# A change to a kernel

A Trainium2 kernel in raw Bass. Each change is traced through the code before it is run; then its result is given, and at the end why.

## The inputs

From the reference program:

~~~python
D_MODEL = 1024
BATCH = 1
SEQ = 512
DEPTH = 1
GRID_W = 64
CTX_LEN = 256
GLA_HEADS = 4
GLA_DK = 64
GLA_DV = 128
GLA_KEY = GLA_HEADS * GLA_DK
GLA_VAL = GLA_HEADS * GLA_DV
GLA_RANK = 16
GLA_CHUNK = 64
GATE_NORMALIZER = 16.0
POOL_WINDOWS = (2, 4, 8, 16)
POOL_GROUPS = 4
POOL_CH = 128
POOL_WIDTH = POOL_GROUPS * POOL_CH
N_BRANCHES = 2
N_EXPERTS = 16
D_EXPERT = 1024
EC_CAPACITY = 2
EPS = 1e-6
CTX_COLS = (GLA_KEY, GLA_VAL, GLA_RANK, GLA_RANK)
N_CTX_COLS = GLA_KEY + GLA_VAL + 2 * GLA_RANK
ALL_COLS = (N_CTX_COLS, GLA_KEY, GLA_VAL, POOL_WIDTH, N_BRANCHES * D_MODEL)
D_IN = N_CTX_COLS + GLA_KEY + GLA_VAL + POOL_WIDTH + N_BRANCHES * D_MODEL
DEPTH_2 = 2
HEAD_DIM = 64
ROPE_THETA = 10000.0
NORM_EPS = 1e-6
QUERY_BLOCK = 128
N_MEM = 256
SWA_HEADS = 8
SWA_KV_HEADS = 2
SWA_WINDOW = 128
NSA_HEADS = 8
NSA_KV_GROUPS = 2
NSA_CMP_BLOCK = 32
NSA_CMP_STRIDE = 16
NSA_SEL_BLOCK = 64
NSA_N_SEL = 16
NSA_WINDOW = 512
NSA_FORCE_BONUS = 1e4
MLA_HEADS = 8
N_BRANCH = 3
def setup_inputs(seed=0):
    out = dict(first_inputs(seed))
    for name, value in second_inputs(seed + 1).items():
        if name != "x":
            out[name + "_2"] = value
    return out
def setup_inputs(seed=0):
    import zlib
    import numpy as np
    out = dict(_drawn_inputs(seed))
    spreads = {}
    factors = {'ctx': 2.72,
     'c_ctx': 3.761,
     'norm1_g': 6.382,
     'norm2_g': 7.023,
     'b_decay': 6.935,
     'gla_norm_g': 8.0,
     'swa_sinks_2': 5.187,
     'nsa_pe_k_2': 8.0,
     'nsa_pe_v_2': 2.712,
     'mla_q_norm_2': 4.65,
     'mla_kv_norm_2': 2.802,
     'norm_xattn_2': 3.425}
    for name, (base, spread) in spreads.items():
        noise = np.random.default_rng([zlib.crc32(name.encode()), seed]).standard_normal(out[name].shape)
        drawn = base * np.exp(spread * noise) if base else spread * noise
        out[name] = jnp.asarray(drawn.astype(out[name].dtype))
    for name, factor in factors.items():
        out[name] = (out[name] * factor).astype(out[name].dtype)
    return out
~~~

## The kernel

This version passes the check below. Parts that the changes do not touch are left out, as marked.

~~~python
from collections import namedtuple
from contextlib import ExitStack
import concourse.bass as bass
from concourse import mybir
import numpy as np
F32 = mybir.dt.float32
I32 = mybir.dt.int32
U32 = mybir.dt.uint32
ALU = mybir.AluOpType
ACT = mybir.ActivationFunctionType
AX = mybir.AxisListType
P = 128
T, D, CTX, MEM = 512, 1024, 256, 256
# ... lines 14 to 26 left out
MASKED = -1e30
# ... lines 28 to 39 left out
SLOTS_ONE, SLOTS_EXPERT, SLOTS_LAYER = slots_of(TILES_ONE), TILES_EXPERT // SLOT, slots_of(TILES_LAYER)
SLOTS_MEM = TILES_MEM // SLOT
MEM_PAIRS = (1, 2, 3, 4)
EXPERT = [entry for pair in range(E // 2) for step in range(6)
# ... lines 44 to 51 left out
def ring_places():
# ... lines 53 to 57 left out
    last, before, count, used = {}, [], [], {}
    for s, p in enumerate(place):
        before.append(last.get(p))
        last[p] = s
        used[p] = used.get(p, 0) + 1
        count.append(used[p])
# ... lines 64 to 99 left out
MLA = {tile: i for i, tile in enumerate(MLA_TILES)}
# ... lines 101 to 108 left out
    for key, nk in ([(("m", 0), KD), ("rms_2", KD), ("rms_f1", KD)]
                    + [((name, l), nk) for l in range(LAYERS)
                       for name, nk in (("mix", KD), ("q", 3), ("kv", 2), ("x", KD), ("f", KD))
                       if l or name != "mix"]
                    + [("final", KD)]):
        out[key] = (len(out), squares, adds, nk)
        squares, adds = squares + nk, adds + nk - 2
    return out
NORMS = norm_table()
def columns(parts):
    at, n = {}, 0
    for name, width in parts:
        at[name] = (n, width)
        n += width
    return at, n
CST, N_CST = columns([("ident", P), ("ones", P), ("recent", P), ("causal", P),
                      ("cmp_add", TT * CB), ("freq", 1), ("freqM", 1),
                      ("sign", 1), ("signM", 1), ("eps", 1), ("eps2", 1)])
CS1, N_CS1 = columns([("maskf", P), ("maskb", P), ("scan", 768)])
CSE, N_CSE = columns([("iota", CAP), ("cidx", 1), ("pairsel", 8 * P)])
PR1, N_PR1 = columns([("ada_b", 48), ("g1", 8), ("g2", 8), ("b_decay", 4), ("gn", 1), ("pool_scale", 4),
                      ("gf", 8), ("gfinal", 8), ("wup", 512), ("wrouter", 256), ("stack", 16), ("poolw", 512), ("c2", 16),
                      ("gm0", 8), ("gm1", 8), ("gmem0", 8), ("gmem1", 8)])
PR2, N_PR2 = columns([("norm_mix", 8), ("norm_x", 8), ("norm_mem", 8), ("norm_ffn", 8), ("qn", 3), ("kvn", 2),
                      ("sinks", 8), ("pek", 16), ("pev", 16), ("w2k", P), ("w2v", P)])
def constants():
    c = np.zeros((P, N_CST), np.float32)
    r = np.arange(P)
    def put(arr, at, name, v):
        o, w = at[name]
        arr[:, o:o + w] = v
    put(c, CST, "ident", np.eye(P))
    put(c, CST, "ones", 1.0)
    put(c, CST, "causal", np.where(r[None, :] <= r[:, None], 0.0, MASKED))
    put(c, CST, "recent", np.where(r[None, :] > r[:, None], 0.0, MASKED))
    t = np.arange(T).reshape(TT, P)
    ok = (16 * np.arange(NCMP)[None, None, :] + 31) <= t[:, :, None]
    add = np.full((TT, P, CB), MASKED / 10, np.float32)
    add[:, :, 0:NCMP] = np.where(ok, 0.0, MASKED)
    put(c, CST, "cmp_add", add.transpose(1, 0, 2).reshape(P, -1))
    f = (np.float32(10000.0) ** (-np.arange(32, dtype=np.float32) / np.float32(32))).astype(np.float32)
    put(c, CST, "freq", f[r % 32][:, None])
    f = (np.float32(10000.0) ** (-np.arange(16, dtype=np.float32) / np.float32(16))).astype(np.float32)
    put(c, CST, "freqM", f[r % 16][:, None])
    put(c, CST, "sign", np.where(r % 64 < 32, -1.0, 1.0)[:, None])
    put(c, CST, "signM", np.where(r % 32 < 16, -1.0, 1.0)[:, None])
    put(c, CST, "eps", EPS)
    put(c, CST, "eps2", EPS * EPS)
    c1 = np.zeros((P, N_CS1), np.float32)
    same = (r[:, None] // CHUNK) == (r[None, :] // CHUNK)
    put(c1, CS1, "maskf", same & (r[:, None] <= r[None, :]))
    put(c1, CS1, "maskb", same & (r[:, None] >= r[None, :]))
    put(c1, CS1, "scan", (np.arange(768) % CHUNK != 0)[None, :])
    ce = np.zeros((P, N_CSE), np.float32)
    put(ce, CSE, "iota", np.arange(CAP)[None, :])
    put(ce, CSE, "cidx", (r % CAP)[:, None])
    sel = np.zeros((P, 8, P), np.float32)
# ... lines 166 to 168 left out
    put(ce, CSE, "pairsel", sel.reshape(P, -1))
    inv = np.zeros((4, ROWS, COLS), np.float32)
    for i, w in enumerate(WINDOWS):
        n = [np.clip(np.arange(m) + w // 2, 0, m) - np.clip(np.arange(m) - w // 2, 0, m) for m in (ROWS, COLS)]
        inv[i] = 1.0 / (n[0][:, None] * n[1][None, :])
    return c, c1, ce, np.ascontiguousarray(np.broadcast_to(inv.reshape(1, -1), (P, 4 * T)))
def two_blocks(nc, stream, xT_d, ctxT_d, memT_d, pos_d, cst_d, cs1_d, cse_d, inv_d, pr1_d, pr2_d, out_d):
    ctx = ExitStack()
    with ctx:
# ... lines 178 to 184 left out
        cst = sb("cst", [P, N_CST])
# ... lines 186 to 192 left out
        bank = ctx.enter_context(nc.psum_tensor("bank", [P, 8, 512], F32))
# ... lines 194 to 274 left out
        more = arena[:, ARENA - MORE * SLOT * P:ARENA].rearrange("p (s c) -> p s c", s=MORE)
# ... lines 276 to 341 left out
        def c_(name):
            o, w = CST[name]
            return cst[:, o:o + w]
        def p1(name, i=None):
            o, w = PR1[name]
            return pr1[:, o:o + w] if i is None else pr1[:, o + i:o + i + 1]
        def p2(name, i=None):
            o, w = PR2[name]
            return pr2[:, o:o + w] if i is None else pr2[:, o + i:o + i + 1]
# ... lines 351 to 354 left out
        slot_read = sem("slot_read")
# ... lines 356 to 434 left out
                return self.first[name] + t
            def bank(self, n):
                return bank[:, self.fixed.get(n, BANK0 + (self.base + n + self.shift) % BANKS), :]
            def wait_made(self, eng, n):
                eng.wait_ge(self.made_sem, self.base + n + 1)
            def wait_taken(self, eng, n):
                eng.wait_ge(self.taken_sem, self.base + n + 1)
        def units():
            out = []
            def pair(sec, qt, nk, kind, qk, values, outs, first=True, final=True, sink=None, gate=None, end=False, joins=False):
                nb = nk // P
                u, j = (out[-1], 1) if joins else (None, 0)
                pv = [(outs[i][0], outs[i][1], values[i][b], i, slice(nk * j + P * b, nk * j + P * b + P),
                       first and b == 0, final and b == nb - 1)
                      for b, i in ([(b, i) for b in range(nb) for i in range(2)] if sec < 3 else
                                   [(b, i) for i in range(2) for b in range(nb)])]
                s = [[(i, slice(nk * j, nk * j + nk), q, k, part is qk[0] and j == 0, part is qk[-1]) for i, (q, k) in enumerate(part)]
                     for part in qk]
                if joins:
                    u["subs"], u["nb"], u["end"] = 2, 2 * nb, end
                    u["s"] = [a + b for a, b in zip(u["s"], s)]
                    u["gate"] = u["gate"] and u["gate"] + [gate]
                    u["pv"] += pv
                    return
                out.append(dict(sec=sec, qt=qt, nk=nk, nb=nb, subs=1, kind=kind, sink=sink, gate=gate and [gate], end=end,
                                s=s, pv=pv))
            half = [slice(64 * g, 64 * g + 64) for g in range(2)]
            for qt in reversed(range(TT)):
                now = slice(P * qt, P * qt + P)
                k0 = max(0, qt - 1)
                for t in range(4):
                    pair(0, qt, P * (qt + 1 - k0), "window",
                         [[(Q[r, t, now], K[r, 0, P * k0:P * (qt + 1)]) for r in half]],
                         [[vtok[:, j, r] for j in range(k0, qt + 1)] for r in half],
                         [(r, slice(P * t, P * t + P)) for r in half], sink=t, end=t == 3)
            for qt in reversed(range(TT)):
                now = slice(P * qt, P * qt + P)
                last = qt == TT - 1
                def compressed():
                    out.append(dict(sec=1, qt=qt, nk=4 * CB, nb=1, subs=1, kind="cmp", sink=None, gate=None, end=last,
                                    s=[[(g, slice(CB * t, CB * t + CB), Q[half[g], t, now], kcmp[half[g], :], True, True)
                                        for t in range(4) for g in range(2)]],
                                    pv=[(half[g], slice(P * t, P * t + P), vcmp[:, t, half[g]], g, slice(0, P),
# ... lines 478 to 480 left out
                for t in range(4):
                    for branch in (1, 2):
                        pair(1, qt, P * (qt + 1), "causal",
                             [[(Q[r, 4 + t, now], K[r, branch - 1, 0:P * (qt + 1)]) for r in half]],
                             [[vtok[:, j, P * branch + r.start:P * branch + r.stop] for j in range(qt + 1)] for r in half],
                             [(r, slice(P * t, P * t + P)) for r in half],
# ... lines 487 to 491 left out
            for qt in reversed(range(TT)):
                now = slice(P * qt, P * qt + P)
                for t in (0, 1, 2, 3) if qt >= 2 else (0, 2, 1, 3):
                    pair(2, qt, P * (qt + 1), "causal",
                         [[(Q[r, t, now], K[r, t, 0:P * (qt + 1)]) for r in half],
                          [(Q[r, 4 + t // 2, now], K[r, 4, 0:P * (qt + 1)])
                           for r in (slice(32 * (t % 2), 32 * (t % 2) + 32), slice(64 + 32 * (t % 2), 96 + 32 * (t % 2)))]],
                         [[vmla[:, j, 64 * hh:64 * hh + 64] for j in range(qt + 1)] for hh in (2 * t, 2 * t + 1)],
                         [(r, slice(P * t, P * t + P)) for r in half], end=t == 3, joins=t >= 2 and qt < 2)
            for qt in range(TT):
                now = slice(P * qt, P * qt + P)
                for t in range(2):
                    pair(3, qt, MEM, "full", [[(Q[:, hh, now], K[:, hh, 0:MEM]) for hh in (2 * t, 2 * t + 1)]],
                         [[vmla[:, j, P * hh:P * hh + P] for j in range(2)] for hh in (2 * t, 2 * t + 1)],
                         [(slice(0, P), slice(P * hh, P * hh + P)) for hh in (2 * t, 2 * t + 1)], end=t == 1, joins=t == 1)
            for i, u in enumerate(out):
                u["s"] = [entry for part in u["s"] for entry in part]
                u["n"] = i
                u["og"] = 4 * u["sec"] + (TT - 1 - u["qt"] if u["sec"] < 3 else u["qt"])
# ... lines 511 to 513 left out
        SECTION = [[u for u in UNITS if u["sec"] == s] for s in range(4)]
        kv_d = [nc.dram_tensor(f"memory_kv{l}", (P, 2048), F32, kind="Internal").ap() for l in range(LAYERS)]
        block = ctx.enter_context(nc.Block())
        @block.sync
        def _(sp):
            def wait_free(s):
# ... lines 520 to 525 left out
                kind, q, k = EXPERT[s - SLOTS_ONE]
                if kind == "memory":
                    sp.wait_ge(kvb_made, 2 * q + 2)
                elif k < 7:
# ... lines 530 to 534 left out
            for s in range(SLOTS):
                if BEFORE[s] is not None:
                    wait_free(BEFORE[s])
                elif PLACE[s] >= RING + MORE:
                    sp.wait_ge(h2k_made, 2 * TT)
                elif s >= RING:
# ... lines 541 to 543 left out
        def _(pe):
# ... lines 545 to 573 left out
            def mm(out, lhsT, rhs, start, stop, loose=False, free=True):
                ins = pe.matmul(out, lhsT, rhs, start=start, stop=stop, skip_group_check=loose)
                if W.owed and free and not stop:
                    ins.then_inc(slot_read, W.owed)
                    W.owed = 0
                return ins
# ... lines 580 to 583 left out
            def gemm(n, rhs, nk, width=T, m=P, normed=None):
                b = begin(n)
                for k in range(nk):
                    if normed is not None:
                        pe.wait_ge(normed[0], normed[1] + k + 1)
                    ins = mm(b[0:m, 0:width], W.tile(), rhs(k), k == 0, k == nk - 1)
                ins.then_inc(N[0].made_sem, 1)
                W.done()
            def token_part(n, quads, lhs, ks, width):
                for k in ks:
                    ins = mm(N[0].bank(n)[:, 0:width], lhs(k), quads[k][:, 0:width], k == 0, k == len(quads) - 1)
                if ks[-1] == len(quads) - 1:
                    ins.then_inc(N[0].made_sem, 1)
            def gemm_tok(n0, lhs, count, nk, width):
                quads = [W.tile(4) for _ in range(nk)]
                for m in range(count):
                    b = begin(n0 + m)
                    for k in range(nk):
                        ins = mm(b[:, 0:width], lhs(k, m), quads[k][:, 0:width], k == 0, k == nk - 1)
                    ins.then_inc(N[0].made_sem, 1)
                W.done()
            def ms_sum(key, width=T):
# ... lines 606 to 610 left out
                mm(bank[:, MS_BANK, 0:width], c_("ones"), sq[:, 0, 0:width], True, False, free=False)
                pe.wait_ge(squared, sq0 + nk)
                mm(bank[:, MS_BANK, 0:width], c_("ones"), sq[:, 1, 0:width], False, True).then_inc(ms_made, 1)
            def product(b, lhs, rhs, count, first, told, after=None):
                for k in range(count):
                    ins = mm(b[:, 0:H2], lhs(k), rhs(k), first and k == 0, k == count - 1, loose=True)
                    if after is not None:
# ... lines 618 to 629 left out
            def merge(e):
                xfold, gate_sums, branch_sums, _, ofold, oq, _, _ = parts[min(e, 1)]
                for i in range(4):
# ... lines 633 to 649 left out
                    elif e:
# ... lines 651 to 660 left out
                    elif i == 0:
# ... lines 662 to 904 left out
            for g in range(4):
                b = begin(n1("poolw", g))
                pe.wait_ge(pooled, g + 1)
                mm(b, pr1[:, pwo + P * g:pwo + P * (g + 1)], pT[:, g, :], True, True).then_inc(made1, 1)
# ... lines 909 to 922 left out
            def part(n, ks):
                for k in ks:
                    ins = mm(N[0].bank(n), W.tile(), xh(k), k == 0, k == KD - 1)
# ... lines 926 to 928 left out
            for i in range(11):
                for dr in range(2):
                    b = begin(kv_no(i, dr))
                    c = i if dr == 0 else (3 - i if i < 4 else 15 - i)
                    r = slice(64 * (c % 2), 64 * (c % 2) + 64)
                    for hh in range(4):
                        half = slice(64 * (hh % 2), 64 * (hh % 2) + 64)
                        ins = mm(b[half, P * (hh // 2):P * (hh // 2) + P],
                                 kdT[c // 8][r, c // 2 % 4, 2 * dr + hh // 2, half],
                                 vall[r, c // 2, P * hh:P * hh + P], True, True, loose=True)
                    ins.then_inc(made1, 1)
                part(n1("pm6" if i < 6 else "g0", 0), ((0, 1), (2, 3), (4,), (5,), (6,), (7,), (0,), (1,), (2,), (3,), (4,))[i])
# ... lines 941 to 944 left out
            def scores(s):
                pr, m = s // 4, s % 4
                banks = [begin(n1(f"s{s}", i)) for i in range(2)]
                for dr in range(2):
                    for i in range(2):
                        o = 256 * (s % 2) + P * dr
                        ins = mm(banks[i][:, o:o + P], km[64 * i:64 * i + 64, 2 * dr + pr, P * m:P * (m + 1)],
                                 qm[64 * i:64 * i + 64, 2 * dr + pr, P * m:P * (m + 1)], True, True, loose=True)
                ins.then_inc(made1, 2)
            def intra(s):
                pr, m = s // 4, s % 4
                pe.wait_ge(masked, s + 1)
                for dr in range(2):
                    for i in range(2):
                        hh = 2 * pr + i
                        ins = mm(bank[:, hh, P * m:P * (m + 1)], vall[:, 2 + m, P * hh:P * (hh + 1)], pmask[s % 2][:, i, dr, :],
                                 m == 0 and dr == 0, False, loose=True, free=False)
                ins.then_inc(intra_done, 1)
                for dr in range(2):
                    for c in (2 * m, 2 * m + 1):
                        at = 4 + c if dr == 0 else 11 - c
                        for i in range(2):
                            r = slice(64 * i, 64 * i + 64)
                            ins = mm(bank[:, 2 * pr + i, CHUNK * c:CHUNK * (c + 1)], SS[r, 2 * dr + pr, at, :],
                                     qe[r, 2 * dr + pr, CHUNK * c:CHUNK * (c + 1)], False,
                                     m == 3 and dr == 1 and c == 7, loose=True, free=False)
                if m == 3:
                    ins.then_inc(heads_done, 2)
            def head_sum(hh):
# ... lines 974 to 976 left out
                mm(bank[:, MS_BANK, :], c_("ones"), osq[:, hh, :], True, True).then_inc(o_summed, 1)
            for s in range(9):
# ... lines 979 to 982 left out
                if s in (0, 1):
                    part(n1("g0"), ((5, 6), (7,))[s])
                elif s < 8:
                    if s % 2 == 0:
                        begin(n1(f"g{s // 2}"))
                    part(n1(f"g{s // 2}"), range(4 * (s % 2), 4 * (s % 2) + 4))
# ... lines 989 to 991 left out
            part(n1("pm7", 0), range(4))
            head_sum(2)
            part(n1("pm7", 0), range(4, 8))
# ... lines 995 to 1003 left out
            for j in range(4):
                for k in range(KD):
                    if j == 0 and k == 4:
                        ms_sum("rms_2")
                    ins = mm(bank[:, j, 0:MEM], W.tile(), mem0[:, k, :], k == 0, k == KD - 1)
# ... lines 1009 to 1012 left out
            for k in range(KD):
                group = slice(32 * (k % 4), 32 * (k % 4) + 32)
                ins = mm(bank[group, MS_BANK, :], pr1[:, wro + 32 * k:wro + 32 * k + 32], h[:, k, :], k < 4, k >= 4, loose=True)
# ... lines 1016 to 1018 left out
            for m in range(TT):
                ins = mm(b[:, E * m:E * m + E], tmp[:, P * m:P * m + P], p1("stack"), True, True)
# ... lines 1021 to 1023 left out
            for m in range(TT):
                ins = pe.transpose(b[0:E, P * m:P * m + P], aff[:, 2, m, :], c_("ident"))
            ins.then_inc(made1, 1)
            for m in range(TT):
                for half in range(2):
# ... lines 1029 to 1033 left out
                    for k in range(4):
                        ins = pe.transpose(bank[:, 2 + i % 3, P * k:P * k + P], h[:, 4 * half + k, P * m:P * m + P], c_("ident"))
                    ins.then_inc(h2k_made, 1)
            quads = [W.tile(4) for _ in range(KD)]
            for m in range(2):
                pe.wait_ge(kv_taken, m + 1)
                for k in range(KD):
                    ins = mm(bank[:, m, :], mem0[:, k, P * m:P * m + P], quads[k], k == 0, k == KD - 1)
# ... lines 1042 to 1045 left out
            for m in range(TT):
                ins = pe.transpose(b[:, E * m:E * m + E], slot[:, P * m:P * m + P], c_("ident")[0:E, 0:E])
            ins.then_inc(made1, 1)
            so = CSE["pairsel"][0]
            def gather(pair):
                if pair:
                    pe.wait_ge(silu_made, 2 * pair)
                for half in range(2):
                    for k in range(4):
                        for m in range(TT):
                            if pair == 0 and half == 0 and k == 0:
                                pe.wait_ge(sel_ready, m + 1)
                            ins = mm(bank[:, half, P * k:P * k + P], h2k[:, m, 512 * half + P * k:512 * half + P * k + P],
                                     selx[:, m, 2 * pair:2 * pair + 2, :].rearrange("p e c -> p (e c)"),
                                     m == 0, m == TT - 1, loose=True)
                    ins.then_inc(xs_made, 1)
            def choose(pair):
                if pair:
                    pe.wait_ge(spread_taken, 8 * pair)
                for i, src in enumerate((slot, affT)):
                    mm(bank[:, 4 + i, :], cse[0:E, so + P * pair:so + P * pair + P], src, True, True
                       ).then_inc(selw_in, 1)
            def spread(pair, behind=None):
                pe.wait_ge(y_taken, 2 * pair + 2)
                pe.wait_ge(selw_made, pair + 1)
                for t in range(8):
                    if t >= 2:
                        pe.wait_ge(spread_taken, 8 * pair + t - 1)
                    mm(bank[:, 4 + t % 2, :], yexp[:, pair % 2, P * t:P * t + P], selw[:, pair % 2, :], True, True
                       ).then_inc(spread_made, 1)
                    if behind is not None and t:
                        behind(t - 1)
            def square_sum(t):
                pe.wait_ge(both_squared, t + 1)
                mm(bank[:, 0, :], c_("ones"), sq[:, t % 2, :], t == 0, t == KD - 1, free=False).then_inc(both_summed, 1)
            def both(b, lhs, told):
                for k in range(8):
                    for j in range(2):
                        ins = mm(b[64 * j:64 * j + 64, :], lhs(k)[:, 64 * j:64 * j + 64], W.tile(4),
# ... lines 1085 to 1087 left out
            def memory_chunk(j):
                if j == 0:
                    pe.wait_ge(hmb_made, KD)
                if j < 2:
                    for i in range(2):
                        for k in range(KD):
                            ins = mm(bank[:, 6, MEM * i:MEM * i + MEM], W.tile(), hmb[:, k, :], k == 0, k == KD - 1,
                                     loose=True, free=False)
                        ins.then_inc(kvb_made, 1)
                else:
                    ws = [W.tile(2) for _ in range(KD)]
                    for m in range(2):
                        for k in range(KD):
                            ins = mm(bank[:, 6, 256 * m:256 * m + 256], hmb[:, k, P * m:P * m + P], ws[k], k == 0, k == KD - 1,
                                     loose=True, free=False)
# ... lines 1103 to 1109 left out
            for pair in range(E // 2):
# ... lines 1111 to 1126 left out
                for half in range(2):
                    pe.wait_ge(a_ready, pair * 2 + (half + 1))
                    for k in range(4):
                        ins = pe.transpose(bank[:, 4 + half, P * k:P * k + P],
                                           acts[:, P * (4 * half + k):P * (4 * half + k) + P], c_("ident"))
# ... lines 1132 to 1144 left out
            for l in range(LAYERS):
                N[0] = Numbers(LAYS[l][0], made2, taken2, LAY_BASE[l], LAY_SHIFT[l], LAY_FIXED)
                no = N[0].no
                ub = l * N_UNITS
                def attend(sec, ready=None, values=None, behind=None):
                    us = SECTION[sec]
                    for s in range(len(us) + 3):
                        if s < len(us):
                            u = us[s]
                            n = ub + u["n"]
                            if ready is not None:
                                ready(s)
                            if n >= 2:
# ... lines 1158 to 1163 stand in the diff
                            n = ub + u["n"]
                            pe.wait_ge(scaled, n + 1)
                            if n >= 1:
                                pe.wait_ge(turned_out, n)
                            for side in range(2):
                                for b in range(u["nb"]):
                                    if sec == 3:
                                        ins = pe.transpose(bank[:, 4 + side, P * b:P * b + P],
                                                           probs[:, n % 3, side, P * b:P * b + P], c_("ident"))
                                        continue
                                    at = 64 * (u["nb"] * side + b)
                                    for i, r in enumerate((slice(0, 64), slice(64, P))):
                                        ins = pe.transpose(bank[:, 4 + i, at:at + 64],
                                                           probs[r, n % 3, side, P * b:P * b + P], c_("ident")[r, r])
                            ins.then_inc(turned, 1)
                        if s >= 3:
# ... lines 1180 to 1183 left out
                            if values is not None:
# ... lines 1185 to 1187 left out
                            for part, cols, v, side, block_, start, stop in u["pv"]:
                                at = 64 * (u["nb"] * side + block_.start // P)
                                ins = mm(bank[part, 6 + og % 2, cols], v, probsT[:, n % 2, side, block_] if sec == 3
                                         else probsT[:, n % 2, :, at:at + 64], start, stop, loose=True)
                            ins.then_inc(pv_made, 1)
                        if behind is not None:
                            behind(s)
                        if sec < 3 and s == len(us):
                            merge_head(1 + 3 * l + sec)
# ... lines 1197 to 1231 left out
                for m in range(16):
                    w = W.tile()
                    for i, r in enumerate((slice(0, 64), slice(64, P))):
                        ins = mm(b[r, 0:2 * NCMP], w[:, r], cmpb[i][:, m, :, :], m == 0, m == 15, loose=True)
# ... lines 1236 to 1240 left out
                for g, r in enumerate((slice(0, 64), slice(64, P))):
                    ins = mm(bank[r, 1, 0:CB], p2("w2k")[0:64, 0:64], cmp_hid[0:64, g, :], True, True, loose=True)
                ins.then_inc(cmp_made, 1)
                for g in range(2):
                    ins = mm(bank[:, 2, 64 * g:64 * g + 64], cmp_hid4[64:P, g, :, :].rearrange("p t c -> p (t c)"),
                             p2("w2v")[64:P, 64:P], True, True, loose=True)
# ... lines 1247 to 1256 left out
                def b_behind(s):
# ... lines 1258 to 1260 left out
                    if s < 3:
                        for k in ((0, 1, 2), (3, 4, 5), (6, 7))[s]:
                            ins = mm(N[0].bank(n), W.tile(), xh(k), k == 0, k == KD - 1)
# ... lines 1264 to 1276 left out
                def mla_tile(kind, i):
                    n = no("mla", MLA[kind, i])
                    if kind == "key":
# ... lines 1280 to 1282 left out
                for kind, i in MLA_TILES[0:8]:
                    mla_tile(kind, i)
# ... lines 1285 to 1291 left out
                def mla_taken(kind, i):
                    N[0].wait_taken(pe, no("mla", MLA[kind, i]))
# ... lines 1294 to 1339 left out
        def _(act):
            act.dma_start(pr1, pr1_d).then_inc(loaded_pr1, 16)
            act.dma_start(x[:, :, :], xT_d).then_inc(loaded_x, 16)
            act.dma_start(cst[:, :], cst_d).then_inc(loaded_cst, 16)
            def norm_squares(key, src, width=T, ready=None, tiles=None):
                i, sq0, add0, nk = NORMS[key]
                for k in range(nk) if tiles is None else tiles:
                    if ready is not None:
# ... lines 1348 to 1351 left out
            def norm_root(key, slot_, features, width=T):
                i = NORMS[key][0]
                act.wait_ge(ms_made, i + 1)
                act.activation(rstd[:, slot_, 0:width], bank[:, MS_BANK, 0:width], ACT.Ln, bias=c_("eps"),
# ... lines 1356 to 1370 left out
            for i, (src, width) in enumerate(((x, T), (hc, CTX))):
# ... lines 1372 to 1380 left out
                act.activation(rstd[:, i, 0:width], bank[:, 3 + i, 0:width], ACT.Ln, bias=c_("eps"), scale=1.0 / D)
# ... lines 1382 to 1531 left out
            for l in range(LAYERS):
# ... lines 1533 to 1535 left out
                def attend(sec, between=None):
                    us = SECTION[sec]
                    for s in range(len(us) + 3):
                        if s < len(us):
# ... lines 1540 to 1545 left out
                            else:
# ... lines 1547 to 1549 left out
                                for i in range(2 * u["subs"]):
                                    side, j = divmod(i, u["subs"])
# ... lines 1552 to 1705 left out
        def _(dve):
# ... lines 1707 to 1709 left out
            def take(N, n, out, src=None, m=P, width=512):
                N.wait_made(dve, n)
                dve.tensor_copy(out, N.bank(n)[0:m, 0:width] if src is None else src).then_inc(N.taken_sem, 1)
# ... lines 1713 to 2025 left out
            def out_round(e2, r):
# ... lines 2027 to 2040 left out
                for g in range(2):
                    dve.wait_ge(oprod_made, 14 * q + g + 1)
                    if e2 == 0:
                        for u in range(2):
                            t = 4 * r + 2 * u + g
                            ins = dve.scalar_tensor_tensor(out=xo_[:, r, u, g, :, :],
                                                           in0=bank[:, one[g], 0:H2].rearrange("p (v t) -> p v t", v=1)
                                                           .to_broadcast([P, 2, H2]), scalar=mods[:, 16 + t, 0:1],
                                                           in1=xo_[:, r, u, g, :, :], op0=ALU.mult, op1=ALU.add)
                    else:
                        ins = dve.tensor_tensor(xo_[:, r, :, g, :, :], xo_[:, r, :, g, :, :],
                                                bank[:, one[g], 0:H2].rearrange("p (u v t) -> p u v t", u=1, v=1)
                                                .to_broadcast([P, 2, 2, H2]), ALU.add)
# ... lines 2054 to 2121 left out
            dve.tensor_tensor(aff[:, 0, :, :], lg, stat[:, 0, :].rearrange("p (m o) -> p m o", o=1)
                              .to_broadcast([P, TT, E]), ALU.subtract).then_inc(taken1, 1)
# ... lines 2124 to 2129 left out
            dve.tensor_tensor(aff[:, 2, :, :], aff[:, 1, :, :], stat[:, 1, :].rearrange("p (m o) -> p m o", o=1)
                              .to_broadcast([P, TT, E]), ALU.mult).then_inc(aff_made, 1)
# ... lines 2132 to 2153 left out
            for m in range(TT):
                dve.tensor_tensor(selx[:, m, :, :],
                                  slot_tok[:, m, :].rearrange("p (e c) -> p e c", c=1).to_broadcast([P, E, CAP]),
                                  ce_("iota").rearrange("p (e c) -> p e c", e=1).to_broadcast([P, E, CAP]),
# ... lines 2158 to 2162 left out
            TWO_PI = 2 * np.pi
            MAGIC = 12582912.0
            C1 = 6.28125
            C2 = float(np.float32(np.floor((TWO_PI - C1) * 2.0 ** 21) / 2.0 ** 21))
            C3 = float(np.float32(TWO_PI - C1 - C2))
            def angles(i):
                s_, c_t, f, sg_ = ((h[:, 1, :], h[:, 0, :], "freq", "sign"),
                                   (h[:, 3, :], h[:, 2, :], "freqM", "signM"))[i]
                dve.tensor_scalar(s_, posf, c_(f), None, ALU.mult)
# ... lines 2172 to 2181 left out
                dve.tensor_scalar(s_, s_, c_(sg_), None, ALU.mult)
# ... lines 2183 to 2226 left out
            for l in range(LAYERS):
# ... lines 2228 to 2232 left out
                def turned_tile(name, j, out, cos_, sin_, factor=1.0, low=0, raw=None):
# ... lines 2234 to 2236 left out
                    if raw is not None:
                        dve.tensor_scalar(raw, N.bank(n), factor, None, ALU.mult)
                    first = turn1 if low == 0 else out
                    dve.scalar_tensor_tensor(out=first, in0=N.bank(n), scalar=factor, in1=cos_, op0=ALU.mult, op1=ALU.mult)
                    dve.scalar_tensor_tensor(out=turn2[low:P, :], in0=rot[low:P, at % 2, :], scalar=factor,
                                             in1=sin_[low:P, :], op0=ALU.mult, op1=ALU.mult)
                    dr()
                    dve.tensor_tensor(out[low:P, :], first[low:P, :], turn2[low:P, :], ALU.add).then_inc(taken2, 1)
                    dr()
                def attend(sec, between=None):
                    us = SECTION[sec]
# ... lines 2248 to 2251 left out
                    for s in range(len(us) + 1):
                        if s < len(us):
                            u = us[s]
                            n, nk = ub + u["n"], u["nk"]
                            S = bank[:, 2 * (n % 2):2 * (n % 2) + 2, :]
                            dve.wait_ge(scored, n + 1)
                            if u["kind"] == "cmp":
# ... lines 2259 to 2261 left out
                                S4 = S[:, :, 0:nk].rearrange("p g (t c) -> p g t c", t=4)
                                dve.tensor_tensor(S4, S4, c_("cmp_add")[:, o:o + CB]
                                                  .rearrange("p (g t c) -> p g t c", g=1, t=1)
                                                  .to_broadcast([P, 2, 4, CB]), ALU.add)
                                dr()
                                nb8 = nbias[:, n % 4, :].rearrange("p (g t) -> p g t", g=2)
                                told(dve.tensor_reduce(nb8, S4, AX.X, ALU.max, negate=True))
                                dve.tensor_tensor(probs[:, n % 3, :, 0:nk].rearrange("p g (t c) -> p g t c", t=4), S4,
                                                  nb8.rearrange("p g (t c) -> p g t c", c=1).to_broadcast([P, 2, 4, CB]),
                                                  ALU.add).then_inc(biased, 1)
                            else:
                                w = nk
                                if u["kind"] == "window":
                                    o = CST["causal"][0] + P - nk
# ... lines 2276 to 2295 stand in the diff
                                else:
                                    ins = dve.tensor_reduce(nbias[:, n % 4, 0:4].rearrange("p (g j) -> p g j", g=2),
                                                            S[:, :, 0:2 * nk].rearrange("p g (j c) -> p g j c", j=2),
                                                            AX.X, ALU.max, negate=True)
                                ins.then_inc(biased, 1)
                        if s >= 1:
                            u = us[s - 1]
                            n = ub + u["n"]
                            dve.wait_ge(exped, n + 1)
                            if u["kind"] == "cmp":
                                p4 = probs[:, n % 3, :, 0:4 * CB].rearrange("p g (t c) -> p g t c", t=4)
                                r8 = rden[:, n % 4, :].rearrange("p (g t) -> p g t", g=2)
# ... lines 2308 to 2312 left out
                                dve.tensor_tensor(p4, p4, r8.rearrange("p g (t c) -> p g t c", c=1)
                                                  .to_broadcast([P, 2, 4, CB]), ALU.mult).then_inc(scaled, 1)
                            else:
                                told(dve.reciprocal(rden[:, n % 4, 0:2 * u["subs"]], den[:, n % 4, 0:2 * u["subs"]]))
                                for i in range(2 * u["subs"]):
                                    side, j = divmod(i, u["subs"])
                                    p = probs[:, n % 3, side, u["nk"] * j:u["nk"] * (j + 1)]
                                    r = rden[:, n % 4, i:i + 1]
                                    if u["gate"] is None:
                                        ins = dve.tensor_scalar(p, p, r, None, ALU.mult)
                                    else:
                                        g = u["gate"][j][side]
                                        ins = dve.tensor_scalar(p, p, r, sgate[:, u["qt"], g:g + 1], ALU.mult, ALU.mult)
                                ins.then_inc(scaled, 1)
                        if between is not None:
# ... lines 2328 to 2364 left out
                def blocks(i, name):
                    for g in range(2):
                        src = shifted[i][:, g, :]
                        win = bass.AP(tensor=src.tensor, offset=src.offset, ap=[list(src.ap[0]), [2, 16], [16, NCMP]])
                        ins = dve.tensor_tensor(cmpb[i][:, :, g, :], win, p2(name).rearrange("p (m o) -> p m o", o=1)
                                                .to_broadcast([P, 16, NCMP]), ALU.add)
# ... lines 2371 to 2384 left out
                for t in range(4):
                    r = slice(CB * t, CB * t + CB)
# ... lines 2387 to 2422 left out
                def mla_take(kind, i):
                    n = no("mla", MLA[kind, i])
                    if kind == "key":
                        take(N, n, K[:, i, :])
                        return
                    if kind == "value":
# ... lines 2429 to 2431 left out
                    if kind == "nope":
                        dve.tensor_scalar(Q[:, i, :], N.bank(n), MLA_D ** -0.5, None, ALU.mult).then_inc(taken2, 1)
                    elif kind == "rope":
# ... lines 2435 to 2457 left out
                def residual(name, tell=False, gain_=None):
                    for t in range(8):
# ... lines 2460 to 2464 left out
                        if gain_ is not None:
# ... lines 2466 to 2501 left out
                def down_sum(p, chunks):
                    s0 = FF_AT[l] + 2 * NFF + 6 * p
                    parts = []
                    for c in chunks:
# ... lines 2506 to 2510 left out
                        parts.append(([a[:, 4 * c:4 * c + n, :] for a in down_sums],
# ... lines 2512 to 2577 left out
                for p in range(4):
                    q = 4 * l + p
                    xq = xflat[:, 2 * T * p:2 * T * p + 2 * T].rearrange("p (i t) -> p i t", i=4)
                    def add_product(i, b, part):
                        dr()
                        dve.wait_ge(down_made, 7 * q + i + 1)
                        dve.tensor_tensor(xq[:, part, :], xq[:, part, :], bank[:, b, 0:H2], ALU.add).then_inc(down_taken, 1)
                    dve.wait_ge(down_made, 7 * q + 1)
                    dve.tensor_tensor(xq, xq, bank[:, 0, 0:H2].rearrange("p (i t) -> p i t", i=1)
                                      .to_broadcast([P, 4, H2]), ALU.add).then_inc(down_taken, 1)
# ... lines 2588 to 2610 left out
def weight_stream(w):
    stream = np.zeros((SLOTS, P, SLOT * P), np.float32)
    at = [0]
    def put(block, tiles=1):
        s, c = divmod(at[0], SLOT)
        stream[s, 0:block.shape[0], c * P:c * P + block.shape[1]] = block
        at[0] += tiles
# ... lines 2618 to 2626 left out
        at[0] = slots * SLOT
# ... lines 2628 to 2634 left out
        if after in LATE_AT:
# ... lines 2636 to 2729 left out
        for kind, i in MLA_TILES:
# ... lines 2731 to 2766 left out
def small_weights(w):
    p1 = np.zeros((P, N_PR1), np.float32)
    def put(arr, at, name, v):
        o, n = at[name]
        arr[:, o:o + n] = v
# ... lines 2772 to 2798 left out
def kernel(**inputs):
# ... lines 2800 to 2812 left out
    args = [nc.dram_tensor(name, a.shape, mybir.dt.from_np(a.dtype), kind="ExternalInput").ap()
            for name, a in arrays.items()]
    args.append(nc.dram_tensor("outT", (P, KD, T), F32, kind="ExternalOutput").ap())
# ... lines 2816 to 2818 left out
~~~

## The check

Each version is built for the chip and then run in the instruction-level simulator with its race detector on. The run must end, and the outputs must be finite and agree with the reference within bounds. A version can fail by a data race, a semaphore race, a deadlock, NaN or inf, wrong values, a read of memory that it has not written, or a refusal by the build. The simulator fills memory that was never written with NaN and refuses most reads of bytes that still belong to an earlier tile. The race detector takes semaphore waits and drains, with what follows from them, as order. Queue order serves between TensorE's matmuls and transposes, except in the row-tile case below; on another engine it does not order a compute instruction's write after an earlier compute instruction's read, whatever the distance. It also counts as data races, when nothing orders them, two engines on one PSUM bank and 32-partition quadrant, reads included; two matmuls from different row tiles of one tiling mode into one bank and quadrant; and two Pool instructions in which different Q7 cores both read or both write the same 16 partitions, the cores being counted from each operand's start partition. A wait on an engine's compute instruction covers its earlier compute instructions. Most reads of SBUF or PSUM bytes last written under another tensor's name are refused, padding included.

## Change 1, to the kernel above

~~~diff
--- before.py
+++ after.py
@@ -1158,6 +1158,13 @@
                                 pe.wait_ge(exped, n - 1)
                             for side, cols, q, k, start, stop in u["s"]:
                                 ins = mm(bank[:, 2 * (n % 2) + side, cols], q, k, start, stop, loose=True)
+                            if u["kind"] == "causal":
+                                for j in range(u["subs"]):
+                                    at = u["nk"] * (j + 1) - P
+                                    for side, i in ((0, 0), (1, 1), (0, 1), (1, 0)):
+                                        r = slice(64 * i, 64 * i + 64)
+                                        ins = mm(bank[:, 2 * (n % 2) + side, at:at + P], c_("ident")[r, :], c_("causal")[r, :],
+                                                 False, i != side, loose=True)
                             ins.then_inc(scored, 1)
                         if 2 <= s <= len(us) + 1:
                             u = us[s - 2]
@@ -2276,20 +2283,11 @@
                                     dve.tensor_tensor(S[:, :, 0:nk], S[:, :, 0:nk],
                                                       cst[:, o:o + nk].rearrange("p (g c) -> p g c", g=1)
                                                       .to_broadcast([P, 2, nk]), ALU.add)
-                                elif u["kind"] == "causal":
-                                    if u["subs"] == 1:
-                                        dve.tensor_tensor(S[:, :, nk - P:nk], S[:, :, nk - P:nk],
-                                                          c_("causal").rearrange("p (g c) -> p g c", g=1)
-                                                          .to_broadcast([P, 2, P]), ALU.add)
-                                    else:
-                                        Sj = S[:, :, 0:2 * nk].rearrange("p g (j c) -> p g j c", j=2)[:, :, :, nk - P:nk]
-                                        dve.tensor_tensor(Sj, Sj, c_("causal").rearrange("p (g j c) -> p g j c", g=1, j=1)
-                                                          .to_broadcast([P, 2, 2, P]), ALU.add)
                                 if u["sink"] is not None:
                                     w = nk + 1
                                     dve.tensor_copy(S[:, :, nk:w], p2("sinks").rearrange("p (g t) -> p g t", g=2)
                                                     [:, :, u["sink"]:u["sink"] + 1])
-                                if u["kind"] != "full":
+                                if u["kind"] == "window":
                                     dr()
                                 if u["subs"] == 1:
                                     ins = dve.tensor_reduce(nbias[:, n % 4, 0:2], S[:, :, 0:w], AX.X, ALU.max, negate=True)
~~~

### Trace

1. The diff, hunk by hunk.
 - Hunk 1 (PE `attend`): for `kind == "causal"`, four matmuls per sub-unit `j` follow the score matmuls. The stationary operand is `c_("ident")[r, :]` and the moving operand is `c_("causal")[r, :]`, with `r` partitions 0-63 or 64-127. The output is `bank[:, 2 * (n % 2) + side, at:at + P]`, start is False and stop is `i != side`. The `scored` increment moves to the last of them.
 - Hunk 2 (DVE `attend`): the two `tensor_tensor` adds of the causal block into `S` are removed, for `subs` 1 and 2.
 - Hunk 2, end: `dr()` now runs only for `"window"`.

2. Arithmetic of the mask. For half `r`, out[m, c] = sum over k in `r` of ident[k, m] * causal[k, c]. This gives causal[m, c] where m is in `r`, and 0 elsewhere. The other terms are 0 times -1e30, which is finite and zero. The two halves together add the whole 128 x 128 triangle, the same table the removed adds used. `MASKED = -1e30` fits in fp32, so no inf arises.

3. Columns. `at = u["nk"] * (j + 1) - P`.
 - Section 1, first causal unit: qt = 3, nk = 512, subs = 1, so at = 384 and columns 384-511 are written, matching the old `nk - P:nk`.
 - A middle trip: qt = 1, nk = 256. In section 2 with subs = 2, at = 128 for j = 0 and 384 for j = 1, matching the old `Sj` view.
 - Last: qt = 0, nk = 128, subs = 2, so at = 0 and then 128.
 All lie inside the 512-column bank. The indices are right.

4. Do the start flags leave the written bits set where the mask must accumulate? In section 1 the score matmul of a unit with subs = 1 is start True, stop True over 0:nk, so its columns have their bits set. In section 2 only `part is qk[0] and j == 0` starts. That start clears the bank, j = 1 overwrites its own columns and sets their bits, and part two adds. The mask comes after all of `u["s"]` with start False, so it adds. The Trainium skill's PSUM page says a matmul without the first flag adds where the bit is set. `stop` has no effect on data, and `loose=True` skips the group check. The values would be right.

5. Who writes the operands? Both `ident` and `causal` are columns of `cst`, loaded by the single `act.dma_start(cst[:, :], cst_d)`. PE has read `c_("ones")` and `c_("ident")` from it long before this section, so the causal columns arrived under the same increment. Operand partitions agree (both 0-63 or both 64-127), and the output covers 128 partitions in PSUM.

6. `mm` may attach `slot_read` to a matmul with stop False. The first two mask matmuls have stop False (`i != side` is False for (0,0) and (1,1)), so an owed increment may land there. That matmul follows the weight reads on PE. `scored` goes on (1,0), where stop is True, so it does not share the instruction with `slot_read`. The count of `scored` stays at one per unit.

7. DVE side. `dve.wait_ge(scored, n + 1)` still stands before `tensor_reduce`. With the causal write gone, DVE no longer writes `S` in causal units, as sinks occur only in window units. The removed `dr()` therefore guarded nothing that remains. The window path keeps its own `dr()`.

8. Reuse of the banks: `pe.wait_ge(exped, n - 1)` precedes the scores of unit n and also precedes the mask matmuls. The ScalarE reads of unit n-2 are covered.

9. Row tiles within one unit. Take section 1, qt = 3, with n even, so the banks are 0 and 1. `u["s"]` has side 0 with `Q[0:64]`, `K[0:64]`, K = 64, which is row tile 0, into bank 0. Side 1 has partitions 64-127, row tile 64, into bank 1. Each bank so far receives one row tile only. The mask order `((0, 0), (1, 1), (0, 1), (1, 0))` then gives:
 - (0,0): row tile 0 into bank 0.
 - (1,1): row tile 64 into bank 1.
 - (0,1): row tile 64 into bank 0, columns 384-511, all four quadrants.
 - (1,0): row tile 0 into bank 1, the same columns.

10. Is anything placed between (0,0) and (0,1)? The code between them is only (1,1), which runs on row tile 64 itself and holds back nothing on row tile 0. There is no `wait_ge` or drain inside the loop, and the first increment comes after all four. Queue order remains. The Trainium skill's PSUM page says that two TensorE writes from different row tiles of one tiling mode into one bank and quadrant collide, and that software must synchronise them. The check excepts row tiles from queue order. Both matmuls have K = 64 and M = 128, so their tiling mode is the same. The score matmul of side 0 (row tile 0) against (0,1) is the same pair again.

11. Does the section 2 code already mix row tiles in one bank, so that the mixture is harmless? Its second part uses 32-row slices `32 * (t % 2)` on side 0, which is another tiling mode than the 64-row scores. In joined units the order `(0, 2, 1, 3)` pairs t = 0 with 2 and t = 1 with 3, so both subs use the same 32-row slice. The transposes send half `i` to bank `4 + i`, and `scores` sends half `i` to `banks[i]`. In those lines two row tiles of one mode never share a bank, whereas the new pair (0,0) and (0,1) does.

12. Weighing. Columns, values, flags, operand writers and DVE waits all close. The cross-half mask matmuls put row tiles 0 and 64 of one mode into one bank and all its quadrants with nothing ordering them. This occurs in the first causal unit and in every later one, on every schedule. The forecast is a data race, namely a PSUM bank conflict between TensorE row tiles.

Verdict before the run: it fails with a data race (chance of passing: 5 in 100).

### Result

The version failed with a data race.

~~~text
PsumBankConflict: PSUM bank conflict (core 0): PE WRITE(bank) and the earlier PE WRITE(bank) both use PSUM bank 0, partitions 0-31, and nothing orders them: the earlier instruction is PE instruction #2813 and engine PE is only synchronized with PE instructions through #2802. PSUM collision: two Tensor Engine matmuls from different row tiles (stationary operands at SBUF partitions 0 and 64, tiling mode 64x128) write the same PSUM bank quadrant (partitions 0-127 and 0-127) without ordering. The PE array runs different row tiles of one tiling mode concurrently; on trn2 this is NRT error 1004 (PSUM_COLLISION) at 4 or more fp32 columns per matmul and silently wrong sums at 1-2 columns.
Prior Instruction I-5555 :  PE Matmult out=[dt.float32@bank_set+384:[[4096, 128], [1, 128]]] in=[dt.float32@cst_set+384:[[646, 64], [1, 128]], dt.float32@cst_set:[[646, 64], [1, 128]]] start_tensor_calc=False stop_tensor_calc=False tile_size=(64, 128) tile_position=(0, 0)  update:S[slot_read]++1
Current Instruction I-5557 :  PE Matmult out=[dt.float32@bank_set+384:[[4096, 128], [1, 128]]] in=[dt.float32@cst_set+41728:[[646, 64], [1, 128]], dt.float32@cst_set+41344:[[646, 64], [1, 128]]] start_tensor_calc=False stop_tensor_calc=True tile_size=(64, 128) tile_position=(64, 0) 
~~~

## Trying a fix

Step 10 found it. I-5555 is mask matmul (0,0), PE #2813, row tile 0; I-5557 is (0,1), row tile 64. Both write bank 0 from column 384; order reaches only #2802. One full-height matmul per side supplies the mask without row tiles of one mode meeting.

~~~diff
--- before.py
+++ after.py
@@ -1162,8 +1162,7 @@
                                 for j in range(u["subs"]):
                                     at = u["nk"] * (j + 1) - P
-                                    for side, i in ((0, 0), (1, 1), (0, 1), (1, 0)):
-                                        r = slice(64 * i, 64 * i + 64)
-                                        ins = mm(bank[:, 2 * (n % 2) + side, at:at + P], c_("ident")[r, :], c_("causal")[r, :],
-                                                 False, i != side, loose=True)
+                                    for side in range(2):
+                                        ins = mm(bank[:, 2 * (n % 2) + side, at:at + P], c_("ident"), c_("causal"),
+                                                 False, True, loose=True)
                             ins.then_inc(scored, 1)
                         if 2 <= s <= len(us) + 1:
~~~

A 128-row matmul is not a row tile of the 64-row mode, so queue order serves; `intra` already mixes 128-row and 64-row matmuls in one bank. Identity times `causal` adds the whole triangle once per side, and stop True keeps `slot_read` off it. `scored` still counts one per unit. The remaining risk is the removed `dr()`, which may have ordered DVE work in left-out lines, hidden until now by the earlier stop. That risk looks modest. Chance of passing: 83 in 100.

The patched version passed the check.

The run confirms that one 128-row mask matmul per side and sub-unit clears the conflict, that the values agree, and that nothing checked needed the removed `dr()`; the patched version was not run on a chip. The patch cures the fault: no two row tiles of one mode now share a bank here, and no wait is added. The mask stays on PE. It gives up only the split into two 64-row halves.

## Why change 1 failed

The rule is that matmuls from different row tiles of one tiling mode may not write one PSUM bank and quadrant unordered; the Trainium skill's PSUM page states it. Before the change, the 64-row scores kept each side on its own half of the rows and in its own bank. A chip would be harmed: that page reports error 1004 at 4 or more fp32 columns, and each of these matmuls has 128.

The trace in hindsight. The forecast was right. Steps 9 and 10 decided it and hold on the pair that the message prints. Step 6's note that `slot_read` may land on an early mask matmul is borne out too. One statement in step 10 is false: "the first increment comes after all four". The (0,0) matmul carries `S[slot_read]++1`, as step 6 allowed. The conclusion stands, because PE waits on nothing between (0,0) and (0,1), and an increment without a wait orders nothing. Recounted, `at` is 384 for nk = 512, and 128 and 384 for the joined nk = 256. Step 5 rests partly on left-out lines for the wait on `cst`. The failing version was not run to the end, so its values stay unconfirmed. The patched version passed with the same tables, columns and start flag, which supports steps 3 and 4, and with the same `dr()` removed, which supports step 7.

To carry over. When matmuls whose operands span fewer than 128 partitions are added to a kernel, list for each PSUM bank and quadrant the operand start partitions of all matmuls that write it, the existing ones included. Two different row tiles of one tiling mode there need a wait or an explicit drain between them, since queue order does not serve; where the contraction can span all 128 partitions, one full-height matmul avoids the pair.
